# A change to a kernel

A Trainium2 kernel in Tile for eight cores. Each change is traced through the code before it is run; then its result is given, and at the end why.

## The inputs

From the reference program:

~~~python
D_MODEL = 2048
BATCH = 1
SEQ = 512
DEPTH = 1
MIX_WIDTH = D_MODEL
GROUP_WIDTH = MIX_WIDTH // 2
ML_HEADS = 4
ML_HEAD_DIM = GROUP_WIDTH // ML_HEADS
RET_HEADS = 4
RET_HEAD_DIM = GROUP_WIDTH // RET_HEADS
SB_HEADS = 16
SB_HEAD_DIM = D_MODEL // SB_HEADS
CHUNK = 128
Q_BLOCK = 128
CONV_WIDTH = 4
FFN_HIDDEN = -(-8 * D_MODEL // (3 * 256)) * 256
IN0_WIDTH = 8 * GROUP_WIDTH + 2 * ML_HEADS
ROPE_BASE = 10000.0
EPS = 1e-6
kernel_name = "hybrid_mlstm_retention_stickbreaking_block"
_drawn_inputs = setup_float32
def setup_float32(seed: int = 0) -> dict:
    key = jax.random.key(0)
    ks = jax.random.split(key, 24)
    f32 = jnp.float32
    dense = lambda k, fi, fo: jax.random.normal(k, (fi, fo), f32) * (fi ** -0.5)
    gain = lambda k, n: 1.0 + 0.02 * jax.random.normal(k, (n,), f32)
    b_gates0 = jnp.concatenate([
        0.1 * jax.random.normal(ks[3], (ML_HEADS,), f32),
        jnp.linspace(3.0, 6.0, ML_HEADS, dtype=f32) + 0.1 * jax.random.normal(ks[4], (ML_HEADS,), f32),
    ])
    return {
        "x": jax.random.normal(ks[0], (BATCH, SEQ, D_MODEL), f32),
        "norm_mix0": gain(ks[1], D_MODEL),
        "w_in0": dense(ks[2], D_MODEL, IN0_WIDTH),
        "b_gates0": b_gates0,
        "w_conv0": jax.random.normal(ks[5], (CONV_WIDTH, 2 * GROUP_WIDTH), f32) * (CONV_WIDTH ** -0.5),
        "g_ml0": gain(ks[6], GROUP_WIDTH),
        "g_ret0": gain(ks[7], GROUP_WIDTH),
        "w_out0": dense(ks[8], MIX_WIDTH, D_MODEL),
        "norm_ffn0": gain(ks[9], D_MODEL),
        "w_gu0": dense(ks[10], D_MODEL, 2 * FFN_HIDDEN),
        "w_down0": dense(ks[11], FFN_HIDDEN, D_MODEL),
        "norm_mix1": gain(ks[12], D_MODEL),
        "w_qkv1": dense(ks[13], D_MODEL, 3 * D_MODEL),
        "w_out1": dense(ks[14], D_MODEL, D_MODEL),
        "norm_ffn1": gain(ks[15], D_MODEL),
        "w_gu1": dense(ks[16], D_MODEL, 2 * FFN_HIDDEN),
        "w_down1": dense(ks[17], FFN_HIDDEN, D_MODEL),
        "final_norm": gain(ks[18], D_MODEL),
    }
def setup_float32(seed=0):
    import zlib
    import numpy as np
    out = dict(_drawn_inputs(seed))
    spreads = {}
    factors = {'g_ml0': 7.412, 'g_ret0': 7.071, 'norm_ffn0': 4.227, 'final_norm': 2.843}
    for name, (base, spread) in spreads.items():
        noise = np.random.default_rng([zlib.crc32(name.encode()), seed]).standard_normal(out[name].shape)
        drawn = base * np.exp(spread * noise) if base else spread * noise
        out[name] = __import__('jax').numpy.asarray(drawn.astype(out[name].dtype))
    for name, factor in factors.items():
        out[name] = (out[name] * factor).astype(out[name].dtype)
    return out
def setup_inputs():
    return {k: jnp.asarray(v).astype(jnp.bfloat16) for k, v in setup_float32(0).items()}
~~~

## The kernel

This version passes the check below.

~~~python
import numpy as np
from concourse import mybir
import concourse.bass as bass
BF = mybir.dt.bfloat16
F32 = mybir.dt.float32
ALL8 = [list(range(8))]
ACT = mybir.ActivationFunctionType
OP = mybir.AluOpType
EPS = 1e-6
PSUM = bass.MemoryType.PSUM
D, S, GW, FH = 2048, 512, 1024, 5632
KT = D // 128
T = 256
MAIN = 640
def input_shard_spec():
    s = ("core_a", "core_b", "hbm")
    return {
        "x": (None, None, s),
        "norm_mix0": (s,),
        "w_out0": (None, s),
        "w_down0": (None, s),
        "norm_ffn0": (s,),
        "final_norm": (s,),
    }
def _tables():
    import ml_dtypes
    i = np.arange(128)
    ident = np.eye(128, dtype=np.float32)
    tri = (i[:, None] <= i[None, :]).astype(np.float32)
    big = np.where(i[:, None] > i[None, :], 1e30, 0.0).astype(np.float32)
    consts = np.concatenate([ident, tri, big, np.ones((128, 128), np.float32)], axis=1)
    pc = np.zeros((8, 32), np.float32)
    for c in range(8):
        f = 1.0 if c < 4 else 0.0
        h = c % 4
        pc[c, 0] = 0.5 * f
        pc[c, 1] = 30.0 * (1 - f)
        pc[c, 2] = f
        pc[c, 3] = 1 - f
        pc[c, 4] = (1 - f) * np.log(1.0 - 2.0 ** (-5.0 - 2.0 * h))
        pc[c, 5] = (1 - f) / 256.0
        if f:
            pc[c, 6 + h] = 1.0
            pc[c, 14 + 4 + h] = 1.0
        pc[c, 22] = c % 2
        pc[c, 23] = 1 - c % 2
        pc[c, 27] = 1 - f
    pc = np.repeat(pc[:, None, :], 128, axis=1).reshape(8 * 128, 32)
    inv = 10000.0 ** (-np.arange(0, 256, 2, dtype=np.float64) / 256)
    ang = inv[:, None] * np.arange(S)[None, :]
    rope = np.zeros((2, 128, 2, S), np.float32)
    rope[0, :, 0] = 1.0
    rope[1, :, 0] = np.cos(ang)
    rope[1, :, 1] = np.sin(ang)
    rope = np.repeat(rope[:, None], 4, axis=1).reshape(8 * 128, 2 * S)
    return consts, np.ascontiguousarray(pc), rope.astype(ml_dtypes.bfloat16), ident.astype(ml_dtypes.bfloat16)
def kernel(tc, ins, outs):
    nc = tc.nc
    V, A, PE, G, SP = nc.vector, nc.scalar, nc.tensor, nc.gpsimd, nc.sync
    pid = nc.partition_id()
    consts_np, pc_np, rope_np, identb_np = _tables()
    identb_d = nc.inline_tensor(identb_np, name="identb_tab")
    consts_d = nc.inline_tensor(consts_np, name="consts_tab")
    pc_d = nc.inline_tensor(pc_np, name="percore_tab")
    rope_d = nc.inline_tensor(rope_np, name="rope_tab")
    hidx = pid % 4
    wbase = pid * 256 + (pid // 4) * 3072
    x = ins["x"][0]
    w_conv0 = ins["w_conv0"]
    w_in, w_gu, w_dn, w_o = ins["w_in0"], ins["w_gu0"], ins["w_down0"], ins["w_out0"]
    from contextlib import ExitStack
    es = ExitStack()
    with es:
        P = es.enter_context(tc.tile_pool(name="persist", bufs=1))
        PS = es.enter_context(tc.tile_pool(name="psum", bufs=2, space=PSUM))
        early = ExitStack()
        E_ = early.enter_context(tc.tile_pool(name="early", bufs=1))
        W = early.enter_context(tc.tile_pool(name="work", bufs=1))
        def psA():
            return PS.tile([128, 512], F32, name="psA", tag="A", bufs=3)
        def psT(dt=F32, shape=None):
            return PS.tile(shape or [128, 512], dt, name="psT", tag="T", bufs=2)
        def psN():
            return PS.tile([128, 512], F32, name="psN", tag="N", bufs=1)
        def psM():
            return PS.tile([128, 512], F32, name="psM", tag="M", bufs=2)
        warm = P.tile([128, 1], F32, name="warm")
        V.memset(warm[:], 0.0)
        A.activation(warm[:], warm[:], ACT.Tanh)
        win = [E_.tile([128, KT, 264 if j == 2 else 256], BF, name=f"win{j}") for j in range(4)]
        def load_win(j, c0, c1):
            step = KT // 4
            for c in range(c0, c1):
                SP.dma_start(
                    out=win[j][:, c * step:(c + 1) * step, 0:256],
                    in_=w_in[c * step * 128:(c + 1) * step * 128, bass.ds(wbase + j * 1024, 256)].rearrange("(k p) c -> p k c", p=128))
        identb = P.tile([128, 128], BF, name="identb")
        A.dma_start(out=identb[:], in_=identb_d[:, :])
        xown = E_.tile([128, 4, 256], BF, name="xown")
        rows0 = E_.tile([2, 128], BF, name="rows0")
        for h in range(2):
            SP.dma_start(out=xown[:, 2 * h:2 * h + 2, :], in_=x[h * T:(h + 1) * T, :].rearrange("(t p) c -> p t c", p=128))
            if h == 0:
                A.dma_start(out=rows0[:], in_=ins["norm_mix0"].rearrange("(k p) -> k p", p=128))
        SP.dma_start(out=win[2][:, :, 256:264], in_=w_in[:, 8192:8200].rearrange("(k p) c -> p k c", p=128))
        load_win(2, 0, 2)
        rows = E_.tile([32, 128], BF, name="rows")
        V.memset(rows[:], 0.0)
        consts = P.tile([128, 512], F32, name="consts")
        for qk_ in range(2):
            A.dma_start(out=rows[qk_ * 8:qk_ * 8 + 8, :],
                        in_=w_conv0[:, bass.ds(hidx * 256 + qk_ * 1024, 256)].rearrange("j (k p) -> j k p", p=128))
        A.dma_start(out=rows[16:18, :], in_=ins["norm_ffn0"].rearrange("(k p) -> k p", p=128))
        A.dma_start(out=rows[18:20, :], in_=ins["g_ml0"][bass.ds(hidx * 256, 256)].rearrange("(k p) -> k p", p=128))
        A.dma_start(out=rows[20:22, :], in_=ins["g_ret0"][bass.ds(hidx * 256, 256)].rearrange("(k p) -> k p", p=128))
        pc = P.tile([128, 32], F32, name="pc")
        bg = P.tile([128, 8], BF, name="bg")
        A.dma_start(out=pc[:], in_=pc_d[bass.ds(pid * 128, 128), :])
        A.dma_start(out=bg[:], in_=ins["b_gates0"].rearrange("(o c) -> o c", o=1).to_broadcast([128, 8]))
        wz = P.tile([128, 512], BF, name="wz")
        V.memset(wz[:], 0.0)
        wps = PS.tile([128, 512], F32, name="psM", tag="M", bufs=2)
        for _ in range(4):
            PE.matmul(wps[:], wz[:, 0:128], wz[:], start=True, stop=True)
        rope = E_.tile([128, 2, S], BF, name="rope")
        def load_rest():
            gate_on(win[2][:, KT // 2, 0:1], xs0[0][:, 0, 0:1])
            load_win(2, 2, 4)
            SP.dma_start(out=consts[:], in_=consts_d[:, :])
            load_win(0, 0, 4)
            SP.dma_start(out=rope[:].rearrange("p a s -> p (a s)"), in_=rope_d[bass.ds(pid * 128, 128), :])
            load_win(1, 0, 4)
        gfin = P.tile([128, 256], BF, name="gfin")
        wo = E_.tile([128, KT, 256], BF, name="wo")
        CH = ((0, 2), (2, 3))
        wgc = [[P.tile([128, KT, n * 128], BF, name=f"wg{c}_{g}") for g in range(2)] for c, (i0, n) in enumerate(CH)]
        def load_wg(c, g, q):
            i0, n = CH[c]
            SP.dma_start(out=wgc[c][g][:, q * 8:(q + 1) * 8, :],
                         in_=w_gu[q * 1024:(q + 1) * 1024, bass.ds(pid * MAIN + i0 * 128 + g * FH, n * 128)].rearrange("(k p) c -> p k c", p=128))
        ident = consts[:, 0:128]
        big = consts[:, 256:384]
        tri = consts[:, 128:256]
        ones = consts[:, 384:512]
        onesb = P.tile([128, 1], BF, name="onesb")
        V.memset(onesb[:], 1.0)
        ones256 = E_.tile([128, 1], BF, name="ones256")
        V.memset(ones256[:], 1.0 / 256.0)
        gmix_ps = psT(BF, [128, 1024])
        PE.transpose(gmix_ps[:, 0:2], rows0[:], identb[0:2, 0:2])
        gmix = E_.tile([128, 2], F32, name="gmix")
        V.tensor_copy(gmix[:], gmix_ps[:, 0:2])
        cw = E_.tile([128, 4, 4], F32, name="cw")
        dg = E_.tile([128, 4, 4, 128], BF, name="dg")
        prm2 = P.tile([128, 24], F32, name="prm2")
        gffn = prm2[:, 16:18]
        gh1 = P.tile([128, 2], F32, name="gh1")
        gh2 = P.tile([128, 2], F32, name="gh2")
        def params():
            pp = psT(BF, [128, 1024])
            PE.transpose(pp[:, 0:32], rows[:], identb[0:32, 0:32])
            V.tensor_copy(prm2[:, 0:22], pp[:, 0:22])
            for j in range(4):
                V.tensor_scalar(cw[:, j, :].rearrange("p (q e) -> p q e", q=2), prm2[:, 0:16].rearrange("p (q j e) -> p q j e", q=2, j=4)[:, :, j, :], pc[:, 2:3], pc[:, 24 + j:25 + j], OP.mult, OP.add)
            for j in range(4):
                for i in range(4):
                    V.tensor_scalar(dg[:, j, i, :], identb[:], cw[:, j, i:i + 1], None, OP.mult)
            V.tensor_scalar(gh1[:], prm2[:, 18:20], pc[:, 2:3], 0.5, OP.mult, OP.mult)
            V.tensor_scalar(gh2[:], prm2[:, 20:22], pc[:, 3:4], 0.5, OP.mult, OP.mult)
        xs1 = E_.tile([128, 2, T], BF, name="xs1")
        xs0 = [E_.tile([128, 2, 128], BF, name=f"xs0_{t}") for t in range(2)]
        xT0 = [E_.tile([128, 8, 2, 128], BF, name=f"xT0_{t}") for t in range(2)]
        xT1 = E_.tile([128, 8, 2, T], BF, name="xT1")
        ssx = E_.tile([128, 4], F32, name="ssx")
        ssxa = E_.tile([128, 8, 4], F32, name="ssxa")
        pre = E_.tile([128, 4, 3 + S], BF, name="pre")
        V.memset(pre[:, :, 0:3], 0.0)
        qk = E_.tile([128, 2, 2, S], BF, name="qk")
        vt = E_.tile([128, 4, 256], BF, name="vt")
        rstd = P.tile([128, 4], F32, name="rstd")
        lf = E_.tile([128, 4], F32, name="lf")
        lfs = E_.tile([128, 4], F32, name="lfs")
        zrow = E_.tile([128, 1], F32, name="zrow")
        V.memset(zrow[:], 0.0)
        V.memset(lfs[:, 0:1], 0.0)
        cc_ = E_.tile([128, 4], F32, name="ccol")
        Mx = E_.tile([128, S], F32, name="Mx")
        x1T = P.tile([128, 2, S], BF, name="x1T")
        ysend = [E_.tile([128, 2, T], BF, name=f"ysend{h}") for h in range(2)]
        yall = [E_.tile([128, 8, 2, T], BF, name=f"yall{h}") for h in range(2)]
        hsend = [P.tile([128, 2, T], BF, name=f"hsend{h}") for h in range(2)]
        hall = [P.tile([128, 8, 2, T], BF, name=f"hall{h}") for h in range(2)]
        ssend = [E_.tile([128, 2], F32, name=f"ssend{h}") for h in range(2)]
        sall = [P.tile([128, 8, 2], F32, name=f"sall{h}") for h in range(2)]
        r2 = [P.tile([128, T], F32, name=f"r2_{h}") for h in range(2)]
        epsc = P.tile([128, 1], F32, name="epsc")
        V.memset(epsc[:], EPS)
        negh = P.tile([128, 1], F32, name="negh")
        V.memset(negh[:], -0.5)
        def rsq(dst, src, n):
            G.tensor_scalar(dst, src, EPS, None, OP.add)
            G.tensor_tensor(dst, dst, negh[:] if n == 1 else negh[:].to_broadcast([128, n]), OP.pow)
        def bcast_rows(dst_ps, cols, pool=None):
            for j in range(2):
                tmp = P.tile([128, 128], F32, name="bctmp", bufs=2)
                V.tensor_scalar(tmp[:], ones, cols[:, j:j + 1], None, OP.mult)
                PE.matmul(dst_ps[:, j * 128:(j + 1) * 128], tmp[:], ident, start=True, stop=True)
        cst = {}
        def own_xT(h):
            pt = psT(BF, [128, 4, 256])
            for m in range(2):
                for tt in range(2):
                    PE.transpose(pt[:, m, tt * 128:(tt + 1) * 128], xown[:, 2 * h + tt, m * 128:(m + 1) * 128], identb[:])
            if h == 0:
                for tt in range(2):
                    for m in range(2):
                        V.tensor_scalar(xs0[tt][:, m, :], pt[:, m, tt * 128:(tt + 1) * 128], gmix[:, m:m + 1], None, OP.mult)
            else:
                for m in range(2):
                    V.tensor_scalar(xs1[:, m, :], pt[:, m, :], gmix[:, m:m + 1], None, OP.mult)
        def xcols(h, k, tt):
            if h == 0:
                return xT0[tt][:, k // 2, k % 2, :]
            return xT1[:, k // 2, k % 2, tt * 128:(tt + 1) * 128]
        def own_ss():
            for t in range(4):
                sq = W.tile([128, 256], BF, name="sqx", bufs=2)
                A.activation(sq[:], xown[:, t, :], ACT.Square, scale=float(D) ** -0.5, accum_out=ssx[:, t:t + 1])
        def stats_x():
            V.reduce_sum(rstd[:], ssxa[:].rearrange("p r t -> p t r"), axis=mybir.AxisListType.X)
            G.tensor_scalar(rstd[:], rstd[:], EPS, None, OP.add)
            G.tensor_tensor(rstd[:], rstd[:], negh[:].to_broadcast([128, 4]), OP.pow)
        def rb_x(h):
            rb_ps = psM()
            bcast_rows(rb_ps, rstd[:, 2 * h:2 * h + 2])
            rb = W.tile([128, T], F32, name="rb", bufs=2)
            V.tensor_copy(rb[:], rb_ps[:, 0:T])
            cst["rb", h] = rb
        def proj_T(h, j):
            ps = psA()
            for k in range(KT):
                for e in range(2):
                    if h == 0:
                        for tt in range(2):
                            PE.matmul(ps[:, e * T + tt * 128:e * T + (tt + 1) * 128], win[j][:, k, e * 128:(e + 1) * 128], xcols(h, k, tt),
                                      start=(k == 0 and e == 0 and tt == 0), stop=(k == KT - 1), skip_group_check=True)
                    else:
                        PE.matmul(ps[:, e * T:(e + 1) * T], win[j][:, k, e * 128:(e + 1) * 128], xT1[:, k // 2, k % 2, :],
                                  start=(k == 0 and e == 0), stop=(k == KT - 1), skip_group_check=True)
                if k < KT - 1:
                    yield
            ps3 = ps[:].rearrange("p (e t) -> p e t", e=2)
            rb3 = cst["rb", h][:].unsqueeze(1).to_broadcast([128, 2, T])
            if j < 2:
                V.tensor_tensor(pre[:, 2 * j:2 * j + 2, 3 + h * T:3 + (h + 1) * T], ps3, rb3, OP.mult)
            else:
                og = W.tile([128, 2, T], BF, name="og")
                V.tensor_tensor(og[:], ps3, rb3, OP.mult)
                cst["og", h] = og
                ogate(h)
            yield
        def qk_chain(h, j):
            ts_ = slice(h * T, (h + 1) * T)
            o0 = h * T
            th = W.tile([128, 2, T], BF, name="th", tag="big", bufs=5)
            if h == 0 or j == 1:
                cps = psT()
                acc = cps[:].rearrange("p (e t) -> p e t", e=2)
                for e in range(2):
                    for t in range(4):
                        PE.matmul(acc[:, e, :], dg[:, t, 2 * j + e, :], pre[:, 2 * j + e, o0 + t:o0 + t + T], start=(e == 0 and t == 0), stop=(t == 3), skip_group_check=True)
            else:
                acc_t = W.tile([128, 2, T], BF, name="acc", tag="big", bufs=5)
                acc = acc_t[:]
                for e in range(2):
                    i = 2 * j + e
                    V.tensor_scalar(acc[:, e, :], pre[:, i, o0 + 3:o0 + 3 + T], cw[:, 3, i:i + 1], None, OP.mult)
                    for t in range(3):
                        V.scalar_tensor_tensor(acc[:, e, :], pre[:, i, o0 + t:o0 + t + T], cw[:, t, i:i + 1], acc[:, e, :], OP.mult, OP.add)
            A.activation(th[:], acc, ACT.Tanh, bias=pc[:, 1:2], scale=pc[:, 0:1])
            qs = W.tile([128, 2, T], BF, name="qs", tag="big", bufs=5)
            V.scalar_tensor_tensor(qs[:], th[:], 1.0, acc, OP.add, OP.mult)
            ra = W.tile([128, 2, T], BF, name="ra", tag="big", bufs=5)
            rs = W.tile([128, 2, T], BF, name="rs", tag="big", bufs=5)
            V.tensor_tensor(ra[:], qs[:], rope[:, 0, ts_].unsqueeze(1).to_broadcast([128, 2, T]), OP.mult)
            V.tensor_tensor(rs[:], qs[:], rope[:, 1, ts_].unsqueeze(1).to_broadcast([128, 2, T]), OP.mult)
            V.tensor_tensor(qk[:, j, 0, ts_], ra[:, 0, :], rs[:, 1, :], OP.subtract)
            V.tensor_tensor(qk[:, j, 1, ts_], ra[:, 1, :], rs[:, 0, :], OP.add)
        def proj_v(h):
            f2 = W.tile([128, 2], F32, name="f2")
            for tt in range(2):
                g = 2 * h + tt
                ps = psA()
                for k in range(KT):
                    PE.matmul(ps[:, 0:264], xcols(h, k, tt), win[2][:, k, :], start=(k == 0), stop=(k == KT - 1))
                    if k % 2 == 1 and k < KT - 1:
                        yield
                vs = W.tile([128, 256], F32, name="vs", bufs=2)
                vm = W.tile([128, 1], F32, name="vm", bufs=2)
                A.activation(vs[:], ps[:, 0:256], ACT.Copy, scale=rstd[:, g:g + 1], accum_out=vm[:])
                V.tensor_scalar(vm[:], vm[:], pc[:, 5:6], None, OP.mult)
                V.tensor_scalar(vt[:, g, :], vs[:], vm[:], None, OP.subtract)
                g8 = W.tile([128, 8], F32, name="g8")
                V.scalar_tensor_tensor(g8[:], ps[:, 256:264], rstd[:, g:g + 1], bg[:], OP.mult, OP.add)
                junk = W.tile([128, 8], F32, name="junk8")
                ig = W.tile([128, 1], F32, name=f"ig{tt}")
                V.scalar_tensor_tensor(junk[:], g8[:], 1.0, pc[:, 6:14], OP.mult, OP.mult, accum_out=ig[:])
                junk2 = W.tile([128, 8], F32, name="junk82")
                V.scalar_tensor_tensor(junk2[:], g8[:], 1.0, pc[:, 14:22], OP.mult, OP.mult, accum_out=f2[:, tt:tt + 1])
                cst["ig", g] = ig
                if tt == 1:
                    cst["f2", h] = f2
                    gates_a(h)
                yield
        def gates_a(h):
            f2 = cst["f2", h]
            ab = W.tile([128, 2], F32, name="ab")
            V.scalar_tensor_tensor(ab[:], f2[:], -1.0, f2[:], OP.mult, OP.max)
            ex = W.tile([128, 2], F32, name="ex")
            A.activation(ex[:], ab[:], ACT.Exp, scale=-1.0)
            ln = W.tile([128, 2], F32, name="ln")
            A.activation(ln[:], ex[:], ACT.Ln, bias=1.0)
            ls = W.tile([128, 2], F32, name="ls")
            V.scalar_tensor_tensor(ls[:], f2[:], 0.0, ln[:], OP.min, OP.subtract)
            V.tensor_scalar(lf[:, 2 * h:2 * h + 2], ls[:], pc[:, 2:3], pc[:, 4:5], OP.mult, OP.add)
            for tt in range(2):
                g = 2 * h + tt
                if g + 1 < 4:
                    V.tensor_tensor(lfs[:, g + 1:g + 2], lfs[:, g:g + 1], lf[:, g:g + 1], OP.add)
        def gates_b(h):
            bcol = psM()
            PE.matmul(bcol[:, 0:2], tri, lf[:, 2 * h:2 * h + 2], start=True, stop=False)
            PE.matmul(bcol[:, 0:2], ones, lfs[:, 2 * h:2 * h + 2], start=False, stop=True)
            for tt in range(2):
                g = 2 * h + tt
                V.tensor_tensor(cc_[:, g:g + 1], cst["ig", g][:], bcol[:, tt:tt + 1], OP.subtract)
            bcol_s = W.tile([128, 2], F32, name="bcol_s")
            V.tensor_copy(bcol_s[:], bcol[:, 0:2])
            cst["bcol", h] = bcol_s
        def gates_c(h):
            ts_ = slice(h * T, (h + 1) * T)
            bcol_s = cst["bcol", h]
            crow = psM()
            bcast_rows(crow, cc_[:, 2 * h:2 * h + 2])
            V.tensor_tensor_scan(Mx[:, ts_], crow[:, 0:T], zrow[:].to_broadcast([128, T]), 0.0 if h == 0 else Mx[:, T - 1:T], OP.max, OP.max)
            mcol = W.tile([128, 2], F32, name="mcol")
            for tt in range(2):
                mj = W.tile([128, 128], F32, name="mj")
                t0 = (2 * h + tt) * 128
                V.scalar_tensor_tensor(mj[:], Mx[:, t0:t0 + 128], 1.0, ident, OP.mult, OP.mult, accum_out=mcol[:, tt:tt + 1])
            emin = W.tile([128, 2], F32, name="emin")
            V.tensor_tensor(emin[:], bcol_s[:], mcol[:], OP.add)
            A.activation(emin[:], emin[:], ACT.Exp, scale=-1.0)
            cst["emin", h] = emin
            dms = []
            for i in range(2 * h + 2):
                off = max(0, (i - 2 * h)) * 128
                w_ = T - off
                Dm = W.tile([128, T], BF, name="Dm", bufs=4)
                if i >= 2 * h:
                    t0 = h * T + off
                    mm = W.tile([128, 128], F32, name="mm")
                    V.tensor_tensor(mm[:], Mx[:, t0:t0 + 128], big, OP.add)
                    A.activation(Dm[:, off:off + 128], mm[:], ACT.Exp, bias=cc_[:, i:i + 1], scale=-1.0)
                    if w_ > 128:
                        A.activation(Dm[:, off + 128:T], Mx[:, t0 + 128:(h + 1) * T], ACT.Exp, bias=cc_[:, i:i + 1], scale=-1.0)
                else:
                    A.activation(Dm[:], Mx[:, ts_], ACT.Exp, bias=cc_[:, i:i + 1], scale=-1.0)
                dms.append((Dm, off))
            cst["dm", h] = dms
        def ogate(h):
            og = cst["og", h]
            tho = W.tile([128, 2, T], BF, name="tho")
            A.activation(tho[:], og[:], ACT.Tanh, scale=0.5)
            lin = W.tile([128, 2, T], BF, name="lin")
            for e in range(2):
                V.tensor_scalar(lin[:, e, :], og[:, e, :], gh2[:, e:e + 1], gh1[:, e:e + 1], OP.mult, OP.add)
            gt = W.tile([128, 2, T], BF, name="gt")
            V.scalar_tensor_tensor(gt[:], tho[:], 1.0, lin[:], OP.add, OP.mult)
            cst["gt", h] = gt
        def scores(h, i):
            Dm, off = cst["dm", h][i]
            sc = psT()
            for e in range(2):
                PE.matmul(sc[:, off:T], qk[:, 1, e, i * 128:(i + 1) * 128], qk[:, 0, e, h * T + off:(h + 1) * T], start=(e == 0), stop=(e == 1))
            wt = W.tile([128, T], BF, name="wt", bufs=2)
            V.scalar_tensor_tensor(wt[:, off:T], sc[:, off:T], 1.0 / 64.0, Dm[:, off:T], OP.mult, OP.mult)
            cst["wt", h, i] = wt
        def nums(h, i):
            n_s = 2 * h + 2
            off = cst["dm", h][i][1]
            wt = cst["wt", h, i]
            if i == 0:
                cst["num", h] = psN()
                cst["den", h] = psM()
            num, den = cst["num", h], cst["den", h]
            for e in range(2):
                PE.matmul(num[:, e * T + off:(e + 1) * T], vt[:, i, e * 128:(e + 1) * 128], wt[:, off:T], start=(i == 0 and e == 0), stop=(i == n_s - 1), skip_group_check=True)
            for tt in range(off // 128, 2):
                PE.matmul(den[:, tt:tt + 1], wt[:, tt * 128:(tt + 1) * 128], onesb[:, 0:1], start=(i == 0 and tt == 0), stop=(i == n_s - 1), skip_group_check=True)
        def hnorm_a(h):
            num, den, emin = cst["num", h], cst["den", h], cst["emin", h]
            dn = W.tile([128, 2], F32, name="dn")
            A.activation(dn[:], den[:, 0:2], ACT.Abs, scale=pc[:, 2:3])
            V.tensor_tensor(dn[:], dn[:], emin[:], OP.max)
            V.tensor_tensor(dn[:], dn[:], dn[:], OP.mult)
            sq = W.tile([128, 2, T], BF, name="sqh")
            A.activation(sq[:].rearrange("p e t -> p (e t)"), num[:], ACT.Square)
            hg = W.tile([128, 2, T], F32, name="hg", tag="hcg", bufs=1)
            V.tensor_tensor(hg[:], num[:].rearrange("p (e t) -> p e t", e=2), cst["gt", h][:], OP.mult)
            cst["hn", h] = (dn, sq, hg)
        def hnorm_b(h):
            dn, sq, hg = cst["hn", h]
            ms = psM()
            for tt in range(2):
                for e in range(2):
                    PE.matmul(ms[:, tt:tt + 1], sq[:, e, tt * 128:(tt + 1) * 128], ones256[:, 0:1], start=(e == 0), stop=(e == 1))
            t1 = W.tile([128, 2], F32, name="t1")
            V.scalar_tensor_tensor(t1[:], dn[:], EPS, ms[:, 0:2], OP.mult, OP.add)
            G.tensor_tensor(t1[:], t1[:], negh[:].to_broadcast([128, 2]), OP.pow)
            cst["t1", h] = t1
        def hnorm_c(h):
            t1b = psM()
            bcast_rows(t1b, cst["t1", h])
            hg = cst["hn", h][2]
            V.tensor_tensor(ysend[h][:], hg[:], t1b[:, 0:T].unsqueeze(1).to_broadcast([128, 2, T]), OP.mult)
        def wout(h):
            ts_ = slice(h * T, (h + 1) * T)
            ps = psA()
            for m in range(2):
                for tt in range(2):
                    PE.matmul(ps[:, m * T + tt * 128:m * T + (tt + 1) * 128], xown[:, 2 * h + tt, m * 128:(m + 1) * 128], identb[:],
                              start=(m == 0 and tt == 0), stop=False, skip_group_check=True)
            for k in range(KT):
                for m in range(2):
                    PE.matmul(ps[:, m * T:(m + 1) * T], wo[:, k, m * 128:(m + 1) * 128], yall[h][:, k // 2, k % 2, :], start=False, stop=(k == KT - 1), skip_group_check=True)
            V.tensor_scalar(hsend[h][:, 0, :], ps[:, 0:T], gffn[:, 0:1], None, OP.mult)
            A.activation(hsend[h][:, 1, :], ps[:, T:2 * T], ACT.Copy, scale=gffn[:, 1:2])
            sq = W.tile([128, 2, T], BF, name="sq1")
            A.activation(sq[:].rearrange("p m t -> p (m t)"), ps[:], ACT.Square, scale=float(D) ** -0.5)
            V.tensor_copy(x1T[:, :, ts_], ps[:].rearrange("p (m t) -> p m t", m=2))
            cst["sq1", h] = sq
        def wout_st(h):
            sq = cst["sq1", h]
            st = psM()
            for tt in range(2):
                for m in range(2):
                    PE.matmul(st[:, tt:tt + 1], sq[:, m, tt * 128:(tt + 1) * 128], onesb[:, 0:1], start=(m == 0), stop=(m == 1))
            V.tensor_copy(ssend[h][:], st[:, 0:2])
        def ffn_stats(h):
            s2 = P.tile([128, 2], F32, name="s2")
            V.reduce_sum(s2[:], sall[h][:].rearrange("p r t -> p t r"), axis=mybir.AxisListType.X)
            rsq(s2[:], s2[:], 2)
            cst["s2", h] = s2
        def ffn_r2(h):
            s2 = cst["s2", h]
            ps = psM()
            bcast_rows(ps, s2)
            V.tensor_copy(r2[h][:], ps[:, 0:T])
        def glu(ps, rrow, dst):
            a = P.tile([128, 2, T], BF, name="gu", bufs=2)
            V.tensor_tensor(a[:], ps[:].rearrange("p (g t) -> p g t", g=2), rrow.unsqueeze(1).to_broadcast([128, 2, T]), OP.mult)
            th = P.tile([128, T], BF, name="guth", bufs=2)
            A.activation(th[:], a[:, 0, :], ACT.Tanh, scale=0.5)
            s_ = P.tile([128, T], BF, name="gus", bufs=2)
            V.scalar_tensor_tensor(s_[:], th[:], 1.0, a[:, 0, :], OP.add, OP.mult)
            V.scalar_tensor_tensor(dst, s_[:], 0.5, a[:, 1, :], OP.mult, OP.mult)
        def up_tile(wgl, c0, hx, rrow, dst):
            ps = psA()
            for g in range(2):
                for k in range(KT):
                    PE.matmul(ps[:, g * T:(g + 1) * T], wgl[g][:, k, c0:c0 + 128], hx[:, k // 2, k % 2, :], start=(k == 0), stop=(k == KT - 1))
                    if k % 2 == 1 and not (g == 1 and k == KT - 1):
                        yield
            glu(ps, rrow, dst)
            yield
        def gate_on(dst, src):
            V.tensor_copy(dst, src)
        REP = "R p f -> S p R f"
        flat = lambda t: t[:].rearrange("p a b -> p (a b)")
        flat8 = lambda t: t[:].rearrange("p r a b -> p r (a b)")
        with tc.collective(replica_groups=ALL8, shared_outs=[t[:] for t in (*xT0, xT1, ssxa, *yall, *hall, *sall)], sems=10) as cc:
            def exch(n, out, src, dst):
                cc.remote_dma_broadcast_einops(out, src, remote_sem=cc.sems[n], repeat=REP)
                cc.wait_inc(cc.sems[n], 16, acquire=[dst[:]])
            es1 = ExitStack()
            es1.enter_context(tc.manual_schedule(engines={mybir.EngineType.SP, mybir.EngineType.PE}))
            own_xT(0)
            for tt in range(2):
                exch(9 * tt, flat8(xT0[tt]), flat(xs0[tt]), xT0[tt])
            load_rest()
            own_ss()
            exch(1, ssxa[:], ssx[:], ssxa)
            wps2 = psM()
            for _ in range(10):
                PE.matmul(wps2[:], xs0[0][:, 0, 0:128], wz[:], start=True, stop=True)
            params()
            stats_x()
            def send_x1():
                own_xT(1)
                exch(2, flat8(xT1), flat(xs1), xT1)
                gate_on(win[3][:, 0, 0:1], xs1[:, 0, 0:1])
                load_win(3, 0, 4)
                SP.dma_start(out=wo[:], in_=w_o[:, :].rearrange("(k p) c -> p k c", p=128))
                for g in range(2):
                    for q in range(2):
                        load_wg(0, g, q)
                SP.dma_start(out=gfin[:], in_=ins["final_norm"].rearrange("(o c) -> o c", o=1).to_broadcast([128, 256]))
                for g in range(2):
                    load_wg(1, g, 0)
            def send_y(h):
                hnorm_c(h)
                exch(3 + 3 * h, flat8(yall[h]), flat(ysend[h]), yall[h])
            def send_h(h):
                wout(h)
                exch(4 + 3 * h, flat8(hall[h]), flat(hsend[h]), hall[h])
            def send_s(h):
                wout_st(h)
                exch(5 + 3 * h, sall[h][:], ssend[h][:], sall[h])
                if h == 0:
                    for g in range(2):
                        gate_on(wgc[1][g][:, 8, 0:1], ssend[0][:, 0:1])
                    for g in range(2):
                        load_wg(1, g, 1)
                ffn_stats(h)
            hs0 = []
            def up_main(h, i, out):
                send = P.tile([128, T], BF, name="hs", bufs=6)
                out.append(send)
                c = 0 if i < CH[1][0] else 1
                return up_tile(wgc[c], (i - CH[c][0]) * 128, hall[h], r2[h][:], send[:])
            def stream():
                for h in range(2):
                    yield from proj_v(h)
                    yield from proj_T(h, 0)
                    yield from proj_T(h, 1)
                    yield from proj_T(h, 3)
                for i in range(5):
                    yield from up_main(0, i, hs0)
            events = {
                16: lambda: send_x1(),
                24: lambda: rb_x(0),
                37: lambda: qk_chain(0, 0),
                36: lambda: gates_b(0),
                41: lambda: gates_c(0),
                60: lambda: rb_x(1),
                57: lambda: qk_chain(0, 1),
                69: lambda: (scores(0, 0), scores(0, 1)),
                74: lambda: (nums(0, 0), nums(0, 1), hnorm_a(0)),
                78: lambda: hnorm_b(0),
                85: lambda: send_y(0),
                97: lambda: gates_b(1),
                101: lambda: (gates_c(1), qk_chain(1, 0)),
                106: lambda: send_h(0),
                113: lambda: send_s(0),
                117: lambda: qk_chain(1, 1),
                132: lambda: (scores(1, 0), scores(1, 1)),
                136: lambda: (nums(1, 0), scores(1, 2)),
                139: lambda: (nums(1, 1), scores(1, 3)),
                142: lambda: (nums(1, 2), nums(1, 3), hnorm_a(1), ffn_r2(0)),
                147: lambda: hnorm_b(1),
                155: lambda: send_y(1),
                178: lambda: send_h(1),
                184: lambda: send_s(1),
            }
            n = 0
            for n, _ in enumerate(stream(), 1):
                if n in events:
                    events.pop(n)()
            assert not events, (n, events.keys())
            es1.close()
        early.close()
        L = es.enter_context(tc.tile_pool(name="late", bufs=1))
        W = es.enter_context(tc.tile_pool(name="work2", bufs=2))
        wtl = [L.tile([128, KT, 128], BF, name=f"wtl{g}") for g in range(2)]
        wd = L.tile([128, 44, 256], BF, name="wd")
        for g in range(2):
            SP.dma_start(out=wtl[g][:], in_=w_gu[:, bass.ds((pid // 2) * 128 + 5120 + g * FH, 128)].rearrange("(k p) c -> p k c", p=128))
        for c in range(4):
            SP.dma_start(out=wd[:, c * 11:(c + 1) * 11, :], in_=w_dn[c * 11 * 128:(c + 1) * 11 * 128, :].rearrange("(k p) c -> p k c", p=128))
        hid = [[L.tile([128, 8, T], BF, name=f"hid{h}_{i}") for i in range(5)] for h in range(2)]
        hidt = L.tile([128, 8, T], BF, name="hidt")
        fin = [L.tile([128, 8, 258], BF, name=f"fin{t}") for t in range(4)]
        with tc.collective(replica_groups=ALL8, shared_outs=[t[:] for t in (*hid[0], *hid[1], hidt, *fin)], sems=15) as cc:
            def send_hid(h, i, send):
                cc.remote_dma_broadcast_einops(hid[h][i][:], send[:], remote_sem=cc.sems[h * 5 + i], repeat=REP)
                cc.wait_inc(cc.sems[h * 5 + i], 16, acquire=[hid[h][i][:]])
            for i in range(5):
                send_hid(0, i, hs0[i])
            hs1 = []
            for i in range(5):
                for n, _ in enumerate(up_main(1, i, hs1)):
                    if i == 0 and n == 8:
                        ffn_r2(1)
                send_hid(1, i, hs1[i])
                if i == 1:
                    ht = L.tile([128, 8, 2, T], BF, name="ht")
                    V.tensor_scalar(flat8(ht), flat8(hall[0]), pc[:, 23:24], None, OP.mult)
                    V.scalar_tensor_tensor(flat8(ht), flat8(hall[1]), pc[:, 22:23], flat8(ht), OP.mult, OP.add)
                    rt = L.tile([128, T], F32, name="rt")
                    V.tensor_scalar(rt[:], r2[0][:], pc[:, 23:24], None, OP.mult)
                    V.scalar_tensor_tensor(rt[:], r2[1][:], pc[:, 22:23], rt[:], OP.mult, OP.add)
                    send = P.tile([128, T], BF, name="hs", bufs=6)
                    for _ in up_tile(wtl, 0, ht, rt[:], send[:]):
                        pass
                    cc.remote_dma_broadcast_einops(hidt[:], send[:], remote_sem=cc.sems[10], repeat=REP)
                    cc.wait_inc(cc.sems[10], 16, acquire=[hidt[:]])
            out_v = outs[0][0]
            es2 = ExitStack()
            es2.enter_context(tc.manual_schedule(engines={mybir.EngineType.PE, mybir.EngineType.DVE, mybir.EngineType.Activation, mybir.EngineType.SP}))
            def down(g):
                h, tt = g // 2, g % 2
                tk = slice(tt * 128, (tt + 1) * 128)
                ps = psA()
                for m in range(2):
                    PE.matmul(ps[:, m * 128:(m + 1) * 128], x1T[:, m, g * 128:(g + 1) * 128], identb[:], start=(m == 0), stop=False, skip_group_check=True)
                ks = [(hid[h][i][:, R, tk], R * 5 + i) for i in range(4) for R in range(8)]
                ks += [(hidt[:, 2 * p + h, tk], 40 + p) for p in range(4)]
                ks += [(hid[h][4][:, R, tk], R * 5 + 4) for R in range(8)]
                for n, (lh, kk) in enumerate(ks):
                    PE.matmul(ps[:, 0:256], lh, wd[:, kk, :], start=False, stop=(n == len(ks) - 1), skip_group_check=True)
                fs = W.tile([128, 258], BF, name="fs")
                sf = W.tile([128, 1], F32, name="sf")
                jk = W.tile([128, 256], BF, name="jk")
                A.activation(jk[:], ps[:, 0:256], ACT.Square, scale=float(D) ** -0.5, accum_out=sf[:])
                V.tensor_tensor(fs[:, 0:256], ps[:, 0:256], gfin[:], OP.mult)
                V.tensor_copy(fs[:, 256:257], sf[:])
                V.tensor_tensor(fs[:, 257:258], sf[:], fs[:, 256:257], OP.subtract)
                cc.remote_dma_broadcast_einops(fin[g][:], fs[:], remote_sem=cc.sems[11 + g], repeat=REP)
                cc.wait_inc(cc.sems[11 + g], 16, acquire=[fin[g][:]])
            def final(g):
                s1 = W.tile([128, 1], F32, name="s1")
                V.reduce_sum(s1[:], fin[g][:, :, 256:258], axis=mybir.AxisListType.XY)
                A.activation(s1[:], s1[:], ACT.Sqrt, bias=epsc[:])
                V.reciprocal(s1[:], s1[:])
                ob = W.tile([128, 8, 256], BF, name="ob")
                for q in range(2):
                    V.tensor_scalar(ob[:, 4 * q:4 * q + 4, :], fin[g][:, 4 * q:4 * q + 4, 0:256], s1[:], None, OP.mult)
                    SP.dma_start(out=out_v[g * 128:(g + 1) * 128, q * 1024:(q + 1) * 1024], in_=ob[:, 4 * q:4 * q + 4, :].rearrange("p r c -> p (r c)"))
            down(0)
            down(1)
            final(0)
            down(2)
            final(1)
            down(3)
            final(2)
            final(3)
            es2.close()
~~~

## The check

Each version is built for the chip and then run in the instruction-level simulator with its race detector on. The run must end, and the outputs must be finite and agree with the reference within bounds. A version can fail by a data race, a semaphore race, a deadlock, NaN or inf, wrong values, a read of memory that it has not written, or a refusal by the build. The simulator fills memory that was never written with NaN and refuses most reads of bytes that still belong to an earlier tile. Tile gives a tile its slot at its first write; tiles of one tag take their slots in the order in which the code first writes them, while other ready work may be reordered; a deadlock over slots is found when the kernel is built.

## Change 1, to the kernel above

~~~diff
--- before.py
+++ after.py
@@ -101,7 +101,7 @@
         for h in range(2):
             SP.dma_start(out=xown[:, 2 * h:2 * h + 2, :], in_=x[h * T:(h + 1) * T, :].rearrange("(t p) c -> p t c", p=128))
             if h == 0:
-                A.dma_start(out=rows0[:], in_=ins["norm_mix0"].rearrange("(k p) -> k p", p=128))
+                SP.dma_start(out=rows0[:], in_=ins["norm_mix0"].rearrange("(k p) -> k p", p=128))
         SP.dma_start(out=win[2][:, :, 256:264], in_=w_in[:, 8192:8200].rearrange("(k p) c -> p k c", p=128))
         load_win(2, 0, 2)
         rows = E_.tile([32, 128], BF, name="rows")
@@ -449,7 +449,11 @@
             V.tensor_copy(ssend[h][:], st[:, 0:2])
         def ffn_stats(h):
             s2 = P.tile([128, 2], F32, name="s2")
-            V.reduce_sum(s2[:], sall[h][:].rearrange("p r t -> p t r"), axis=mybir.AxisListType.X)
+            sa = sall[h]
+            s4 = P.tile([128, 4, 2], F32, name="s4")
+            G.tensor_tensor(s4[:], sa[:, 0:4, :], sa[:, 4:8, :], OP.add)
+            G.tensor_tensor(s4[:, 0:2, :], s4[:, 0:2, :], s4[:, 2:4, :], OP.add)
+            G.tensor_tensor(s2[:], s4[:, 0, :], s4[:, 1, :], OP.add)
             rsq(s2[:], s2[:], 2)
             cst["s2", h] = s2
         def ffn_r2(h):
@@ -457,6 +461,9 @@
             ps = psM()
             bcast_rows(ps, s2)
             V.tensor_copy(r2[h][:], ps[:, 0:T])
+            held, cst["hold"] = cst.get("hold") or (), None
+            for a in held:
+                glu(*a)
         def glu(ps, rrow, dst):
             a = P.tile([128, 2, T], BF, name="gu", bufs=2)
             V.tensor_tensor(a[:], ps[:].rearrange("p (g t) -> p g t", g=2), rrow.unsqueeze(1).to_broadcast([128, 2, T]), OP.mult)
@@ -472,7 +479,10 @@
                     PE.matmul(ps[:, g * T:(g + 1) * T], wgl[g][:, k, c0:c0 + 128], hx[:, k // 2, k % 2, :], start=(k == 0), stop=(k == KT - 1))
                     if k % 2 == 1 and not (g == 1 and k == KT - 1):
                         yield
-            glu(ps, rrow, dst)
+            if cst.get("hold") is not None:
+                cst["hold"].append((ps, rrow, dst))
+            else:
+                glu(ps, rrow, dst)
             yield
         def gate_on(dst, src):
             V.tensor_copy(dst, src)
@@ -492,9 +502,8 @@
             own_ss()
             exch(1, ssxa[:], ssx[:], ssxa)
             wps2 = psM()
-            for _ in range(10):
+            for _ in range(8):
                 PE.matmul(wps2[:], xs0[0][:, 0, 0:128], wz[:], start=True, stop=True)
-            params()
             stats_x()
             def send_x1():
                 own_xT(1)
@@ -523,7 +532,11 @@
                     for g in range(2):
                         load_wg(1, g, 1)
                 ffn_stats(h)
+            def hp(f, *a):
+                with tc.high_priority():
+                    f(*a)
             hs0 = []
+            cst["hold"] = []
             def up_main(h, i, out):
                 send = P.tile([128, T], BF, name="hs", bufs=6)
                 out.append(send)
@@ -539,27 +552,29 @@
                     yield from up_main(0, i, hs0)
             events = {
                 16: lambda: send_x1(),
-                24: lambda: rb_x(0),
+                10: lambda: params(),
+                28: lambda: rb_x(0),
                 37: lambda: qk_chain(0, 0),
-                36: lambda: gates_b(0),
-                41: lambda: gates_c(0),
+                40: lambda: gates_b(0),
+                45: lambda: gates_c(0),
                 60: lambda: rb_x(1),
                 57: lambda: qk_chain(0, 1),
                 69: lambda: (scores(0, 0), scores(0, 1)),
-                74: lambda: (nums(0, 0), nums(0, 1), hnorm_a(0)),
-                78: lambda: hnorm_b(0),
-                85: lambda: send_y(0),
+                74: lambda: (nums(0, 0), nums(0, 1), hp(hnorm_a, 0)),
+                78: lambda: hp(hnorm_b, 0),
+                85: lambda: hp(send_y, 0),
                 97: lambda: gates_b(1),
                 101: lambda: (gates_c(1), qk_chain(1, 0)),
                 106: lambda: send_h(0),
-                113: lambda: send_s(0),
+                116: lambda: send_s(0),
                 117: lambda: qk_chain(1, 1),
                 132: lambda: (scores(1, 0), scores(1, 1)),
                 136: lambda: (nums(1, 0), scores(1, 2)),
                 139: lambda: (nums(1, 1), scores(1, 3)),
-                142: lambda: (nums(1, 2), nums(1, 3), hnorm_a(1), ffn_r2(0)),
-                147: lambda: hnorm_b(1),
-                155: lambda: send_y(1),
+                142: lambda: (nums(1, 2), nums(1, 3), hp(hnorm_a, 1)),
+                152: lambda: ffn_r2(0),
+                147: lambda: hp(hnorm_b, 1),
+                155: lambda: hp(send_y, 1),
                 178: lambda: send_h(1),
                 184: lambda: send_s(1),
             }
~~~

### Trace

1. Hunks in order.
   - The `rows0` load moves from `A` to `SP`.
   - `ffn_stats` swaps one Vector reduce of `sall[h]` for three `G.tensor_tensor` adds through the new persist tile `s4` [128,4,2] F32.
   - `ffn_r2` drains `cst["hold"]`, calling `glu` on each entry.
   - `up_tile` appends `(ps, rrow, dst)` to the list while it is not None.
   - Warm-up matmuls drop from 10 to 8, and `params()` leaves the prologue.
   - `hp` wraps a call in `tc.high_priority()`, and `cst["hold"] = []` is set.
   - Events: `params` at 10, `rb_x(0)` 28, `gates_b(0)` 40, `gates_c(0)` 45, `send_s(0)` 116, `ffn_r2(0)` 152. The `hnorm_*` and `send_y` calls get `hp`.

2. `rows0` on SP. The transfer goes between the two `xown` loads, and its sole reader is `PE.transpose(gmix_ps[:, 0:2], rows0[:], identb[0:2, 0:2])`. The tile, its [2,128] shape and the dtype are unchanged, and no cast or transpose rides on the DMA. The dependency follows the tile, not the queue, so the reader still waits for the load.

3. Stream counts. `proj_v` yields at k=1,3,...,13 plus one at the end, so 8 per `tt` and 16 in all. `proj_T` yields 15+1=16. One half is 16+48=64, so two halves end at n=128. An `up_tile` yields 8 for g=0, 7 for g=1 and 1 at the end, 16 in all. Tiles 0 to 4 therefore span 129-144, 145-160, 161-176, 177-192 and 193-208. All 26 event keys are distinct and at most 184, so the final assert holds.

4. Is `params` at 10 early enough? It writes `prm2`, `cw`, `dg`, `gh1` and `gh2`. `dg` and `cw` are first read in `qk_chain(0, 0)` at 37. `gh1` and `gh2` are first read in `ogate(0)`, run just before yield 64. `gffn` is first read in `wout(0)` at 106. Nothing in `proj_v(0)`, `stats_x` or `send_x1` reads them. Tag T then goes gmix, `own_xT(0)`, `pp` at 10, `own_xT(1)` at 16. Two slots suffice because each earlier tile is copied out by Vector work that does not depend on a later one. Every first reader comes after n=10.

5. Shifted early events. `proj_T(0, 0)` spans 17-32 and reads `cst["rb", 0]` after its k=15 matmuls, before yield 32; `rb_x(0)` is at 28, so the key exists. `gates_b(0)` at 40 needs `ig` and `lf`, set before yield 16. `gates_c(0)` at 45 needs `bcol` from 40. `scores(0, ...)` at 69 needs `dm` from 45, and `qk` from 37 and 57. `qk_chain(0, 1)` at 57 reads `pre` finished by 48. No key is read before it is made.

6. `send_s(0)` at 116. It reads `cst["sq1", 0]` from 106. `sq1` is next written by `wout(1)` at 178, so the single slot is safe. `qk_chain(1, 1)` at 117 reads `pre` completed by 112. The `load_wg(1, g, 1)` quarter is issued in SP program order, and wgc[1] is first read by `up_main(0, 2)` from 161. That too is ordered through the tile.

7. The new adds in `ffn_stats`. `sa[:, 0:4, :]` and `sa[:, 4:8, :]` are SBUF F32, 8 elements each; `s4` is filled whole. The second add reads `s4[:, 0:2]` and `s4[:, 2:4]` and writes `s4[:, 0:2]`, each element at its own position. The third sums rows 0 and 1 into `s2` [128,2]. The total is ranks (0+4)+(2+6)+(1+5)+(3+7), all eight once. The Trainium skill's GPSIMD page warns that consecutive Pool instructions are no barrier between cores; here each core reads only its own 16 partitions, and Tile also tracks the tiles. No PSUM operand reaches `G`. The arrival is covered by `cc.wait_inc(cc.sems[n], 16, acquire=[dst[:]])` with dst `sall[h]`, issued before `ffn_stats(h)`.

8. Can `G` now block a send that a peer needs? The adds wait on `sall[0]`, whose sends follow `ssend[0]` on every core, already traced at 116. The old code also put `G` behind this value, through `rsq`. The wait depends only on earlier work on all eight cores, so no cycle forms.

9. Single-slot `s2` and `s4`. `s2` for h=0 is read in `ffn_r2(0)` at 152; `s2` for h=1 is first written at 184. Its last reader precedes the next writer in program order.

10. The held list. Tile 0 finishes before yield 144: `cst["hold"]` is `[]`, which is not None, so it is appended. At 152 `r2[0]` is copied, the list becomes `held`, the key becomes None, and `glu` runs once. Tile 1, before yield 160, calls `glu` directly. `ffn_r2(1)` in the second collective sees None, so `held` is `()`, and later `up_tile` calls go direct. `rrow` is an access pattern on `r2[0]`, written before the drained `glu` reads it.

11. Does holding starve tag A, `bufs=3`? `proj_T(1, 3)` is evacuated by 128. From 129 tile 0 holds one slot, from 145 tile 1 a second, from 161 tile 2 a third. Tile 3 at 177 needs tile 0's slot, freed by `glu` after `ffn_r2(0)`, whose matmuls are on the PE queue at 152. `wout(1)` at 178 takes tile 1's slot, freed by its `glu` traced before 160. PE never waits for a release that needs a later PE instruction. The `hs` tiles get first writes in order: hs0[0] at 152, hs0[1] at 160.

12. Tag M around 152, `bufs=2`: `den` from 136, last read in `hnorm_a(1)` at 142; `ms` 147, read by `t1`; `r2` rows 152; `t1b` 155. Alternation leaves at most one older tile live while a new one is filled. `ffn_r2(0)` waits on remote `sall[0]`, from sends at 116, before `send_y(1)`; that dependency points backward.

13. `hp` on `hnorm_a`, `hnorm_b` and `send_y`. Does priority break order? PE and SP are under `manual_schedule`. Vector, Scalar and Pool work may move only when ready, and tags such as `bctmp` keep first-write order. The exchanges use sems 3 and 6, each sent once; the full set 0-9 has one exchange apiece, so no wait can be met by another transfer's increments.

14. Space: `s4` adds 32 B. Persist is about 76 KB, early 98 KB and work 23 KB, near 197 KB against about 212,800 B usable, well clear. `wps2` is never read, so 8 matmuls rather than 10 change nothing.

15. Forecast. The riskiest new access is the delayed read of tile 0's PSUM by the drained `glu`. It is closed by three A slots and `ffn_r2(0)` at 152, before tile 3 asks for a slot at 177. No fault was found; what remains is the builder's handling of `tc.high_priority()` around collective calls, whose lines are not printed. A pass is expected.

Verdict before the run: it passes the check (chance of passing: 88 in 100).

### Result

The version passed the check.

## Why change 1 passed

A near version read memory that it had not written, or went out of bounds:

~~~text
concourse.bass_interp.WorkerFailure: Worker process crashed during simulation: 1 (exit code 1), 2 (exit code 1), 3 (exit code 1), 4 (exit code 1), 5 (exit code 1), 6 (exit code 1), 7 (exit code 1)
Worker 1 raised RuntimeError: Attempt to read data for sbuf tensor r2_0_202 (id: 64) accessed memory that's uninitialized
(The other workers' errors are in this exception's `raised`, and on stderr.)
~~~

From that version to this one:

~~~diff
--- before.py
+++ after.py
@@ -462,4 +462,7 @@
             bcast_rows(ps, s2)
             V.tensor_copy(r2[h][:], ps[:, 0:T])
+            held, cst["hold"] = cst.get("hold") or (), None
+            for a in held:
+                glu(*a)
         def glu(ps, rrow, dst):
             a = P.tile([128, 2, T], BF, name="gu", bufs=2)
@@ -477,5 +480,8 @@
                     if k % 2 == 1 and not (g == 1 and k == KT - 1):
                         yield
-            glu(ps, rrow, dst)
+            if cst.get("hold") is not None:
+                cst["hold"].append((ps, rrow, dst))
+            else:
+                glu(ps, rrow, dst)
             yield
         def gate_on(dst, src):
@@ -531,4 +537,5 @@
                     f(*a)
             hs0 = []
+            cst["hold"] = []
             def up_main(h, i, out):
                 send = P.tile([128, T], BF, name="hs", bufs=6)
~~~

The place most likely to break is the first read of `r2[0]`. Tile follows the order in which the code traces accesses, so a read traced before the write sees unwritten bytes.

`up_main(0, 0)` covers yields 129 to 144, and its `glu` was traced just before yield 144. In the passing kernel `ffn_r2(0)` stood at 142, so `V.tensor_copy(r2[h][:], ps[:, 0:T])` came first. The change moves it to 152, inside tile 1.

The near version has no hold list. Its `glu(ps, rrow, dst)` therefore reads `r2[0]` at 144, eight yields before the copy. That fits its message, "sbuf tensor r2_0_202 ... uninitialized". The message names the tensor but not the reader; the reader is likely the `V.tensor_tensor` of tile 0.

Here `cst["hold"].append((ps, rrow, dst))` defers that call. `ffn_r2(0)` writes `r2[0]`, sets the key to None and only then runs `glu(*a)`. Tile 1 reaches its own `glu` before yield 160, after the copy.

The delay keeps tile 0's `psA` slot longer. Tag A has three slots and tiles 1 and 2 take the other two. Tile 3 needs the slot again only after yield 176, long after 152. The ordering rule comes from the code and the message.

On a chip. No chip run of this version is shown, and a pass in the simulator leaves that open.

The trace in hindsight. The forecast was right. Step 10 decided it: it places tile 0's append before 144, the copy and drained `glu` at 152, and tile 1's direct `glu` before 160. Step 11 closes the cost of the delay, the PSUM slot. Step 14 is false in "early 98 KB" and "near 197 KB": the early pool's tiles sum to 99,382 bytes, and with persist 75,974 and work about 22,700 the total is about 198,000, still under the about 212,800 usable. Step 4 is false where it says that `cw` is first read in `qk_chain(0, 0)` at 37: that call takes the `dg` branch, and `cw` is read first inside `params()` to build `dg`, then by `qk_chain(1, 0)` at 101; both follow its write, so the conclusion stands. Step 15 calls the held PSUM read the riskiest access, while the near run shows the order on `r2[0]` was the fragile point. The open doubt about `tc.high_priority()` around collective calls, which rested on lines not printed, is settled by the pass for the build and simulator.

To carry over. When a step that produces a value is moved later in a hand-numbered event schedule, number the yield at which each consumer is traced, and check that every consumer now before it is deferred until after the write and that the deferral frees its PSUM slot before the slot is needed again.
